# A change to a kernel

A Trainium2 kernel in raw Bass. Each change is traced through the code before it is run; then its result is given, and at the end why.

## The inputs

From the reference program:

~~~python
D_MODEL = 1024
BATCH = 1
SEQ = 1024
DEPTH = 2
DEC_BATCH = 8
DEC_SEQ = 1
PAST_LEN = 1024
PAGE_SIZE = 128
N_A_LAYERS = DEPTH // 2
N_B_LAYERS = DEPTH - N_A_LAYERS
MIX_W = 3 * D_MODEL // 4
MEM_W = D_MODEL - MIX_W
HEAD_DIM = 64
MEM_HEADS = MEM_W // HEAD_DIM
MEM_TOKENS = 256
MLSTM_HEADS = 4
MLSTM_DH = MIX_W // MLSTM_HEADS
MLSTM_CHUNK = 64
NSA_HEADS = MIX_W // HEAD_DIM
NSA_KV_HEADS = 2
NSA_GROUP = NSA_HEADS // NSA_KV_HEADS
CMP_LEN = 32
CMP_STRIDE = 16
CMP_HIDDEN = 128
SLC_BLOCK = 64
N_SELECT = 8
WINDOW = 512
WIN_QBLOCK = 128
SLC_QBLOCK = 64
REL_BUCKETS = 32
REL_MAX_EXACT = 16
REL_MAX_DIST = 128
D_FF = -(-(8 * D_MODEL) // (3 * 256)) * 256
A_COLS = 4 * MIX_W + 2 * MLSTM_HEADS + MEM_W
B_COLS = MIX_W + 3 * NSA_HEADS + MEM_W
KV_COLS = 3 * 2 * NSA_KV_HEADS * HEAD_DIM
EPS = 1e-6
NEG = -1e30
FORCED = 1e6
kernel_name = 'yoco_mlstm_nsa_decode_step'
~~~

The reference program's inputs, by name, type and shape:

~~~text
x_prompt: float32 [1, 1024, 1024]
x_sample: float32 [8, 1, 1024]
state_mlstm_c: float32 [1, 8, 4, 192, 192]
state_mlstm_n: float32 [1, 8, 4, 192]
state_mlstm_m: float32 [1, 8, 4]
cache_mem_kv: float32 [2, 8, 256, 2, 4, 64]
cache_cmp_kv: float32 [80, 128, 2, 2, 64]
cache_slc_kv: float32 [80, 128, 2, 2, 64]
cache_win_kv: float32 [8, 512, 2, 2, 64]
page_table: int32 [8, 8]
mem_prompt: float32 [1, 256, 1024]
g_mix: float32 [2, 1024]
w_in_a: float32 [1, 1024, 3336]
b_if: float32 [1, 8]
g_hnorm: float32 [1, 192]
w_in_b: float32 [1, 1024, 1060]
g_q: float32 [1, 64]
b_gate: float32 [1, 36]
rel_table: float32 [32, 12]
g_kv: float32 [1024]
w_kv: float32 [1024, 768]
g_k_slc: float32 [64]
g_k_win: float32 [64]
g_k_cmp: float32 [64]
cmp_pos: float32 [32, 2, 64]
cmp_w1: float32 [2, 32, 64, 128]
cmp_b1: float32 [2, 128]
cmp_w2: float32 [2, 128, 64]
cmp_b2: float32 [2, 64]
w_mem_kv: float32 [2, 1024, 512]
g_mem_k: float32 [2, 64]
g_mem_q: float32 [2, 64]
w_out: float32 [2, 1024, 1024]
g_ffn: float32 [2, 1024]
w_gu: float32 [2, 1024, 5632]
w_down: float32 [2, 2816, 1024]
~~~

## The kernel

This version passes the check below. Parts that the changes do not touch are left out, as marked.

~~~python
from contextlib import ExitStack
import concourse.bass as bass
from concourse import mybir
import numpy as np
F32 = mybir.dt.float32
F32R = mybir.dt.float32r
I32 = mybir.dt.int32
ALU = mybir.AluOpType
ACT = mybir.ActivationFunctionType
AX = mybir.AxisListType.X
P = 128
DM = 1024
SEQ = 1024
NB = 8
N = SEQ + NB
KC = DM // P
CH = N // 3
MIX = 768
HD = 64
MH = 4
DH = MIX // MH
MEM = 256
NH = 12
FF = 2816
FT = FF // P
# ... lines 26 to 28 left out
NT = SEQ // P
# ... lines 30 to 32 left out
    cols, at = [], 0
# ... lines 34 to 67 left out
    cols, at = [], 0
# ... lines 69 to 87 left out
    R = NB * NH
# ... lines 89 to 100 left out
    at = np.arange(len(d))
# ... lines 102 to 111 left out
def step(nc, A, O, stop=99):
    with ExitStack() as ctx:
        top = [(nc.sbuf_base + 63) // 64 * 64]
        def place(name, shape, dt=F32, at=None):
            size = 4 * int(np.prod(shape[1:]))
            where = top[0] if at is None else at
            if at is None:
                top[0] += (size + 63) // 64 * 64
            return nc.alloc_sbuf_tensor_at(name, list(shape), dt, offset=where)
        def sem(name):
            return ctx.enter_context(nc.semaphore(name))
        xT = place("xT", [P, KC, N])
        x_end = top[0]
# ... lines 125 to 131 stand in the diff
        gain = place("gain", [P, A["gain"].shape[1]])
        mem_kT = place("mem_kT", [P, 2, 2, MEM])
# ... lines 134 to 137 left out
        arena = top[0]
        arena_end = nc.sbuf_usable_end
        mix = place("mix", [P, KC, N], at=arena)
        a2 = arena + 4 * KC * N
# ... lines 142 to 148 left out
        hid_hi = place("hid_hi", [P, 8, N], F32R, at=arena)
        hid_lo = place("hid_lo", [P, 8, N], F32R, at=arena + 32 * N)
# ... lines 151 to 153 left out
        ps = ctx.enter_context(nc.psum_tensor("ps", [P, 8, 512], F32))
# ... lines 155 to 159 left out
        con_in = sem("con_in")
        w_in = [sem("w_in0"), sem("w_in1")]
        w_hi_ready, w_lo_ready = sem("w_hi_ready"), sem("w_lo_ready")
        tile_done = sem("tile_done")
        tile_free = sem("tile_free")
        hid_ready = sem("hid_ready")
        fence_s = sem("fence")
        out_s = sem("out_s")
        outs = [0]
        def fence(eng, n):
            eng.drain()
            eng.sem_inc(fence_s, 1)
            eng.wait_ge(fence_s, 3 * n)
        segs, t = {}, 0
# ... lines 174 to 185 left out
        def ffn_segs(l):
            at = 0
            for q in range(3):
                k0, k1 = FCUT[q], FCUT[q + 1]
                seg(f"gu{l}{q}", 2 * (k1 - k0), 8, f"w_gu{l}", 2 * k0)
                seg(f"dn{l}{q}", 8, k1 - k0, f"w_dn{l}{q}", 0)
        ffn_segs(0)
        seg("kv", 6, 8, "w_kv", 0)
        seg("b_q", 9, 8, "w_b", 0)
# ... lines 195 to 205 stand in the diff
            else:
                rest = range(n)
            for i in rest:
                body(i, T0 + i, (T0 + i) % 2, i // 2)
        def load_seg(sp, name):
            _, _, kk, src, at = segs[name]
            def body(i, T, slot, j):
                if not (isinstance(T, int) and T < 2):
                    sp.wait_ge(w_lo_ready, T - 1)
                sp.dma_start(w_raw[:, slot, 0:kk * P], A[src][i + at]).then_inc(w_in[slot], 16)
# ... lines 216 to 233 left out
        def seg_act(act, name, evac=None, first=False, chain=True):
            T0, n, kk = segs[name][:3]
            if first:
                split_hi(act, T0, T0 % 2, kk)
            def body(i, T, slot, j):
                nk = kk_after(name, i)
                if nk and (chain or not (isinstance(i, int) and i == n - 1)):
                    split_hi(act, T + 1, 1 - slot, nk)
                if evac:
                    evac(i, T, slot, j)
            tiles(act, name, body)
        def seg_dve(dve, name, evac=None, first=False, chain=True):
            T0, n, kk = segs[name][:3]
            if first:
                split_lo(dve, T0, T0 % 2, kk)
            def body(i, T, slot, j):
                nk = kk_after(name, i)
                if nk and (chain or not (isinstance(i, int) and i == n - 1)):
                    split_lo(dve, T + 1, 1 - slot, nk)
# ... lines 253 to 259 stand in the diff
                pe.wait_ge(w_lo_ready, T + 1)
# ... lines 261 to 266 stand in the diff
                                           a[:, k, c * cut:(c + 1) * cut],
# ... lines 268 to 274 stand in the diff
            return ap.rearrange("p (c t) -> p c t", c=3)
        n_sq, n_add, n_ss, n_rt, n_h, n_hi = (sem(x) for x in ("n_sq", "n_add", "n_ss", "n_rt", "n_h", "n_hi"))
        def norm_act(act, k, x_ready=None):
# ... lines 278 to 285 left out
            act.activation(three(n_r[:, :]), acc(0), ACT.Sqrt, bias=eps_c[:, 0:1], scale=1.0 / DM).then_inc(n_rt, 1)
            for c in range(KC):
                act.wait_ge(n_h, 8 * k + c + 1)
                act.activation(h_hi[:, c, :], n_t[:, c % 2, :], ACT.Copy).then_inc(n_hi, 1)
# ... lines 290 to 315 left out
        s_hi = sem("s_hi")
        s_n = [0]
        def split_act(act, base, src, n):
            for c in range(KC):
                act.activation(h_hi[:, c, 0:n], src[:, c, 0:n], ACT.Copy).then_inc(s_hi, 1)
        def split_dve(dve, base, src, n):
            for c in range(KC):
                dve.wait_ge(s_hi, base + c + 1)
                dve.tensor_tensor(h_lo[:, c, 0:n], src[:, c, 0:n], h_hi[:, c, 0:n].bitcast(F32), ALU.subtract)
        ld = sem("ld")
        m_ev, m_tr, m_tv = sem("m_ev"), sem("m_tr"), sem("m_tv")
        hn_sq, hn_ss, hn_rt, hn_o = sem("hn_sq"), sem("hn_ss"), sem("hn_rt"), sem("hn_o")
        hn_base = {"pe": 0, "act": 0, "dve": 0}
        def hnorm_act(act, src, n, cut, ncut, sq, rt):
# ... lines 330 to 336 left out
            for t in range(n):
                if t >= 2:
                    act.wait_ge(hn_o, b + t - 1)
                act.activation(sq[:, t % 2, 0:cut * ncut], src(t), ACT.Square).then_inc(hn_sq, 1)
# ... lines 341 to 366 left out
        def mem_sp(sp):
            sp.dma_start(con[:, :], A["con"]).then_inc(con_in, 16)
            sp.dma_start(gain[:, :], A["gain"]).then_inc(con_in, 16)
            sp.dma_start(mix[:, :, 0:256], A["memT"]).then_inc(ld, 16)
            load_seg(sp, "mem")
            sp.dma_start(xT[:, :, :], A["xT"]).then_inc(ld, 16)
        def mem_act(act):
# ... lines 374 to 388 left out
            for t in range(8):
                l, j = t // 4, t % 4
                act.dma_start(O["o_mem"][t], mem_kT[:, l, j, :] if j < 2 else mix[:, t, 256:512]).then_inc(out_s, 16)
# ... lines 392 to 401 left out
        def mem_pe(pe):
# ... lines 403 to 406 left out
            for l in range(2):
                for pair in range(2):
# ... lines 409 to 412 left out
                                          mix[:, 4 * l + 2 + pair, 256 + m * P:256 + (m + 1) * P], C("ident"))
# ... lines 414 to 420 stand in the diff
        v_tr, v_cp = sem("v_tr"), sem("v_cp")
        def proj_a_act(act):
            def to(buf, off=0, scale=None):
                def evac(i, T, slot, j):
                    act.wait_ge(tile_done, T + 1)
                    if scale is None:
# ... lines 427 to 432 left out
            act.activation(vsT[:, :, :], kT[:, :, SEQ:N], ACT.Copy).then_inc(a_ev, 1)
# ... lines 434 to 449 left out
        def proj_a_dve(dve):
            seg_dve(dve, "a_v", None, first=True)
            def turned(i, T, slot):
                for half in range(2):
                    dve.wait_ge(v_tr, 2 * i + half + 1)
                    for p0, n, h, c0 in v_heads(i):
                        ins = dve.tensor_copy(
                            v_ext[:, 4 * half:4 * half + 4, h, c0:c0 + n],
                            ps[:, 6 + half, :].rearrange("p (s d) -> p s d", s=4)[:, :, p0:p0 + n])
                    ins.then_inc(v_cp, 1)
            T0 = segs["a_q"][0]
# ... lines 461 to 467 left out
        def proj_a_pe(pe):
            seg_pe(pe, "a_v")
            pe.wait_ge(a_ev, 1)
            T0 = segs["a_q"][0]
# ... lines 472 to 495 left out
        at = [wk_at + 8 * N]
        def work(name, shape, dt=F32):
            size = (4 * int(np.prod(shape[1:])) + 31) // 32 * 32
            t = place(name, shape, dt, at=at[0])
            at[0] += size
            return t
# ... lines 502 to 507 left out
        acol = work("acol", [P, NT, MH])
        wcol = work("wcol", [P, MH, NT])
        nMT = work("nMT", [P, MH])
        dg = work("dg", [4, 4])
        m_out = work("m_out", [4, 1 + NB])
        sm_in = work("sm_in", [4, NB])
        sm = work("sm", [4, 3 * NB])
        sm_t = work("sm_t", [4, NB])
# ... lines 516 to 522 stand in the diff
        m_x, m_sq, m_d2, m_var, m_r, m_o = (sem(x) for x in ("m_x", "m_sq", "m_d2", "m_var", "m_r", "m_o"))
        R0, R1, R2 = gz, rows0, rows1
        one = lambda p0, n: con[p0:p0 + n, _C["ones"][0]:_C["ones"][0] + 1]
        def gates_act(act):
# ... lines 527 to 543 left out
            act.dma_start(O["o_m"], m_out[:, :]).then_inc(out_s, 16)
# ... lines 545 to 724 left out
        c_t, c_k, c_c, c_e = sem("c_t"), sem("c_k"), sem("c_c"), sem("c_e")
# ... lines 726 to 755 left out
        def state_act(act):
            for h in range(MH):
                act.wait_ge(c_c, h + 1)
                act.activation(c_out[:, h, 0, :], ps[:, 3, 0:DH + 1], ACT.Copy)
                act.activation(c_out[0:64, h, 1, :], ps[0:64, 4, 0:DH + 1], ACT.Copy).then_inc(c_e, 1)
            act.wait_ge(c_e, MH)
            act.dma_start(O["o_cb"], c_out[:, :, 0, :]).then_inc(out_s, 16)
            act.dma_start(O["o_cs"], c_out[0:64, :, 1, :]).then_inc(out_s, 16)
# ... lines 764 to 770 stand in the diff
        nb_ = work("nb_", [P, MH, NB])
        ns_ = work("ns_", [P, 2, NB])
        kwb = work("kwb", [P, MH, NB])
        kws = work("kws", [P, 2, NB])
        num = work("num", [P, 2, MH * NB])
        nsq = work("nsq", [P, 2, MH * NB])
        den2 = work("den2", [P, MH * NB])
# ... lines 778 to 798 stand in the diff
                tl, p0, r = parts(h)[q]
                if q == 0:
# ... lines 801 to 803 left out
                    for qq, (tt, pp, rr) in enumerate(parts(h)):
                        idt = con[pp:pp + rr, _C["ident"][0] + pp:_C["ident"][0] + pp + rr]
                        c0 = P * qq
# ... lines 807 to 811 left out
                if n:
                    pe.wait_ge(cs_w, n)
                for b in range(4):
                    mm = pe.matmul(ps[p0:p0 + r, b, 0:2 * DH], k_s[:, P * q:P * q + r], vdiag[:, 2 * b:2 * b + 2, :],
                                   start=True, stop=True)
                mm.then_inc(e_kv, 1)
                pe.wait_ge(cs_w, n + 1)
                for b in range(NB):
# ... lines 820 to 826 stand in the diff
            for h in range(MH):
# ... lines 828 to 832 left out
        def samples_act(act):
            for n in range(8):
                h, q = n // 2, n % 2
                _, p0, r = parts(h)[q]
                if q == 0:
                    act.wait_ge(e_t, h + 1)
                    if h:
# ... lines 840 to 847 stand in the diff
            act.activation(s_rr[:, :], s_rr[:, :], ACT.Ln)
            act.drain()
            act.activation(s_rr[:, :], s_rr[:, :], ACT.Exp, scale=-0.5).then_inc(e_g, 1)
            act.dma_start(O["o_nb"], nb_[:, :, :]).then_inc(out_s, 16)
# ... lines 852 to 861 stand in the diff
            dve.tensor_tensor(nb_[:, :, :], nb_[:, :, :], dec, ALU.mult)
            for r in range(2):
# ... lines 864 to 866 left out
                dve.tensor_tensor(ns_[rows], ns_[rows], dec[rows, r::2, :], ALU.mult)
            dve.drain()
            dve.tensor_tensor(nb_[:, :, :], nb_[:, :, :], kwb[:, :, :], ALU.add)
# ... lines 870 to 874 left out
            for n in range(8):
                h, q = n // 2, n % 2
                tl, p0, r = parts(h)[q]
                if q == 0:
                    dve.wait_ge(e_t, h + 1)
                    dve.tensor_scalar(vw_s[:, :], ps[0:NB, 7, 0:DH], wT[:, h:h + 1], None, ALU.mult)
                    dve.drain()
                    if h:
# ... lines 883 to 894 stand in the diff
            for e, w in ((0, P), (1, 64)):
# ... lines 896 to 920 left out
        og_s = sem("og_s")
# ... lines 922 to 940 left out
        ma_pt = place("ma_pt", [P, 8, P], at=b2 + 8192)
# ... lines 942 to 944 left out
        (ma_ld, ma_s, ma_m, ma_e, ma_n, ma_t, ma_c, ma_pv, ma_o, ma_z) = (
            sem(x) for x in ("ma_ld", "ma_s", "ma_m", "ma_e", "ma_n", "ma_t", "ma_c", "ma_pv", "ma_o", "ma_z"))
        U = NT + 1
        def mem_load(sp, l):
            sp.dma_start(mk_s[:, :, :, :], A["c_mk"][l]).then_inc(ma_ld, 16)
            sp.dma_start(mv_s[:, :, :, :], A["c_mv"][l]).then_inc(ma_ld, 16)
        def attend_pe(pe, l):
            base = l * U
            def scores(i):
                if i >= 2:
                    pe.wait_ge(ma_e, base + i - 1)
                if i < NT:
                    for h in range(MH):
                        p0 = 64 * (h % 2)
                        mm = pe.matmul(ps[:, 2 * (i % 2) + h % 2, (h // 2) * MEM:(h // 2 + 1) * MEM],
                                       mix[p0:p0 + 64, 6 + h // 2, i * P:(i + 1) * P], mem_kT[p0:p0 + 64, l, h // 2, :],
                                       start=True, stop=True)
                else:
                    pe.wait_ge(ma_z, l + 1)
                    pe.wait_ge(ma_ld, 32 * (l + 1))
                    for j in range(2):
                        for b in range(NB):
# ... lines 967 to 976 stand in the diff
                if i < NT:
# ... lines 978 to 981 left out
                else:
# ... lines 983 to 988 stand in the diff
                if i < NT:
                    for h in range(MH):
                        p0 = 64 * (h % 2)
                        for m in range(2):
                            mm = pe.matmul(ps[p0:p0 + 64, 6 + i % 2, (h // 2) * P:(h // 2 + 1) * P],
                                           mem_v[:, l, m, h * HD:(h + 1) * HD], ma_pt[:, 2 * h + m, :],
                                           start=(m == 0), stop=(m == 1))
                else:
                    for j in range(2):
                        for b in range(NB):
                            for m in range(2):
                                mm = pe.matmul(ps[:, 6 + i % 2, 32 * j + 4 * b:32 * j + 4 * b + 4],
# ... lines 1001 to 1010 stand in the diff
                    ins = act.activation(ma_p[0:rows, i % 2, h, :], ps[0:rows, 2 * (i % 2) + h % 2, (h // 2) * MEM:(h // 2 + 1) * MEM],
# ... lines 1012 to 1028 stand in the diff
                                   ACT.Copy).then_inc(ma_o, 1)
                else:
                    for h in range(MH):
                        p0, j = 64 * (h % 2), h // 2
# ... lines 1033 to 1038 stand in the diff
            dve.drain()
            for h in range(MH):
                p0, j = 64 * (h % 2), h // 2
                q2 = qz[:, j, :, :].rearrange("p b c -> p (b c)")
                dve.tensor_copy(q2[p0:p0 + 64, h:h + 36 * (NB - 1) + 1:36], mix[p0:p0 + 64, 6 + j, SEQ:N])
            dve.drain()
            dve.sem_inc(ma_z, 1)
            def maxes(i):
                dve.wait_ge(ma_s, base + i + 1)
                rows, hs = (P, MH) if i < NT else (32, 1)
                src = (ps[:, 2 * (i % 2):2 * (i % 2) + 2, :].rearrange("p a (h m) -> p (a h) m", h=2) if i < NT
                       else ps[0:32, 2 * (i % 2), 0:MEM].unsqueeze(1))
                dve.tensor_reduce(ma_f[0:rows, 0, i % 2, 0:hs], src, AX, ALU.max)
# ... lines 1052 to 1061 stand in the diff
                dve.drain()
                for h in range(hs):
                    c = (h % 2) * 2 + h // 2
# ... lines 1065 to 1070 stand in the diff
                if i < NT:
# ... lines 1072 to 1077 stand in the diff
                dve.tensor_tensor(three(xT[:, i, :]), three(xT[:, i, :]), acc(slot), ALU.add).then_inc(tile_free, 1)
            seg_dve(dve, name, evac, first, chain)
        f_h = sem("f_h")
        f_n = {"act": 0, "dve": 0, "pe": 0}
        def ffn_act(act, l):
            for q in range(3):
                name = f"gu{l}{q}"
                T0, n = segs[name][:2]
                base = f_n["act"]
                def evac(i, T, slot, j, par=T0 % 2):
# ... lines 1088 to 1091 left out
                    else:
                        act.wait_ge(tile_free, T + 1)
                        act.activation(hid_hi[:, j, :], f_t[:, :], ACT.Copy).then_inc(f_h, 1)
# ... lines 1095 to 1097 left out
        def ffn_dve(dve, l):
            for q in range(3):
                name = f"gu{l}{q}"
                T0, n = segs[name][:2]
                base = f_n["dve"]
                def evac(i, T, slot, j, base=base, par=T0 % 2):
# ... lines 1104 to 1109 left out
                    dve.wait_ge(f_h, j + (base + 1))
                    dve.tensor_tensor(hid_lo[:, j, :], f_t[:, :], hid_hi[:, j, :].bitcast(F32),
                                      ALU.subtract).then_inc(hid_ready, 1)
                seg_dve(dve, name, evac, first=(q == 0))
                f_n["dve"] += n // 2
                add_x(dve, f"dn{l}{q}", chain=(q < 2))
        def ffn_pe(pe, l):
# ... lines 1117 to 1124 stand in the diff
            size = (4 * int(np.prod(shape[1:])) + 31) // 32 * 32
            t = place(name, shape, dt, at=at[0])
            at[0] += size
            return t
        k_at = [a2]
        kk = pack(k_at, "kk", [80, 2, 2, SEQ])
        vv = pack(k_at, "vv", [P, 2, NT, P])
# ... lines 1132 to 1164 left out
        kv_e = sem("kv_e")
        b_ld, b_pe, b_ac, b_dm, b_br = sem("b_ld"), sem("b_pe"), sem("b_ac"), sem("b_dm"), sem("b_br")
        kv_t, kv_c = sem("kv_t"), sem("kv_c")
# ... lines 1168 to 1172 left out
        def bias_sp(sp):
            sp.dma_start(oh[:, :], A["oh"]).then_inc(b_ld, 16)
            sp.dma_start(tab[0:32, :], A["table"]).then_inc(b_ld, 16)
            sp.dma_start(anti[:, :], A["anti"]).then_inc(b_ld, 16)
            for br in range(2):
                for g in range(2):
                    sp.dma_start(kk[64:80, br, g, :], A["blocks"]).then_inc(b_ld, 16)
# ... lines 1180 to 1209 left out
        def keys_act(act):
            tl = lambda t: mix[:, 2 + 2 * t, :]
# ... lines 1212 to 1218 left out
            act.dma_start(O["o_kv"], mix[:, 0:6, :]).then_inc(out_s, 16)
# ... lines 1220 to 1226 left out
        def keys_dve(dve):
            tl = lambda t: mix[:, 2 + 2 * t, :]
# ... lines 1229 to 1240 left out
        z_ld, z_pg = sem("z_ld"), [sem("z_pg0"), sem("z_pg1")]
        z_x, z_t, z_h, z_g, z_o, z_oc, z_pe0, z_hb = (sem(x) for x in ("z_x", "z_t", "z_h", "z_g", "z_o", "z_oc", "z_pe0", "z_hb"))
        z_u, z_th, z_n, z_n2, z_nt, z_nc = (sem(x) for x in ("z_u", "z_th", "z_n", "z_n2", "z_nt", "z_nc"))
        def cmp_sp(sp):
            sp.dma_start(w1[:, :, :, :], A["w1"]).then_inc(z_ld, 16)
            sp.dma_start(w2[:, :, :], A["w2"]).then_inc(z_ld, 16)
            sp.dma_start(posT[:, :, :], A["posT"]).then_inc(z_ld, 16)
            sp.dma_start(b2r[:, :], A["b2r"]).then_inc(z_ld, 16)
            sp.dma_start(gkr[:, :], A["gkr"]).then_inc(z_ld, 16)
            sp.dma_start(pt_s[:, :], A["pt"]).then_inc(b_dm, 16)
            sp.wait_ge(b_dm, 48)
            for b in range(NB):
                if b >= 2:
                    sp.wait_ge(z_t, 4 * (b - 1))
                for pg in range(8):
                    v = sp.value_load(pt_s[0:1, b * 8 + pg:b * 8 + pg + 1], min_val=0, max_val=A["cmp"].shape[0] - 1)
                    sp.dma_start(pages[64 * (pg % 2):64 * (pg % 2) + 64, b % 2, pg // 2, :], A["cmp"][v]).then_inc(z_pg[b % 2], 16)
        def cmp_pe(pe):
# ... lines 1259 to 1263 left out
            def turn(s):
                pe.wait_ge(z_pg[(s - 1) % 2], 16 * 8 * ((s - 1) // 2 + 1))
                for c in range(2):
                    for g in range(2):
                        k = 4 * (s - 1) + 2 * c + g
                        if k >= 2:
                            pe.wait_ge(z_x, 4 + k - 1)
                        for q in range(4):
                            o = (2 * c + g) * P
                            mm = pe.transpose(ps[:, k % 2, q * P:(q + 1) * P], pages[:, (s - 1) % 2, q, o:o + P], C("ident"))
                        mm.then_inc(z_t, 1)
# ... lines 1275 to 1429 left out
        (j_s, j_m, j_e, j_n, j_t, j_4, j_5, j_v, j_o) = (sem(x) for x in (
            "j_s", "j_m", "j_e", "j_n", "j_t", "j_4", "j_5", "j_v", "j_o"))
        (u_q, u_s, u_x, u_e, u_k, u_mt, u_m, u_t) = (sem(x) for x in (
            "u_q", "u_s", "u_x", "u_e", "u_k", "u_mt", "u_m", "u_t"))
        ga_s, ga_t, ga_c, c2_ld = sem("ga_s"), sem("ga_t"), sem("ga_c"), sem("c2_ld")
# ... lines 1435 to 1438 left out
        def gates1_pe(pe):
            for s in range(NT):
                pe.transpose(ps[:, 6, s * 36:(s + 1) * 36], g_raw[:, s * P:(s + 1) * P], C("ident", 36, 0, 36))
            pe.transpose(ps[0:NB, 7, 0:36], g_raw[:, SEQ:N], C("ident", 36, 0, 36)).then_inc(ga_t, 1)
# ... lines 1443 to 1517 left out
            dve.tensor_tensor(rk[:, 0, :], rk[:, 0, :], K2("before"), ALU.mult)
# ... lines 1519 to 1546 left out
        def nsa_pe(pe):
            def scores(n):
                u, z, br = job(n)
                g, i, _ = unit(u)
                if n >= 2:
                    pe.wait_ge(j_e, n - 1)
                pe.wait_ge(u_m, u + 1)
                r = 64 if br else 80
                k0 = first_key(n) * P
                nk = nkt(n) * P
                for c in range(0, nk, 512):
                    w = min(512, nk - c)
                    mm = pe.matmul(ps[:, 2 * (n % 2) + c // 512, 0:w], qs[0:r, u % 2, z, :],
                                   kk[0:r, br, g, k0 + c:k0 + c + w], start=True, stop=True)
                mm.then_inc(j_s, 1)
            def turn(n):
                pe.wait_ge(j_n, n + 1)
                pe.wait_ge(j_4, uses4[("J", n)])
                if nkt(n) > 4:
                    pe.wait_ge(j_5, uses5[("J", n)])
                for t in range(nkt(n)):
                    mm = pe.transpose(ps[:, 4 + t // 4, (t % 4) * P:(t % 4 + 1) * P], pj[:, n % 2, t * P:(t + 1) * P], C("ident"))
                mm.then_inc(j_t, 1)
            def values(n):
                u, z, br = job(n)
                g, i, w = unit(u)
                p0 = 64 * (z % 2)
                o = ps[p0:p0 + 64, 6, (z // 2) * P:(z // 2 + 1) * P]
                if n % 12 == 0 and u:
                    pe.wait_ge(j_o, u)
                if n % 12 == 0:
                    pe.wait_ge(j_4, uses4[("D", u)] + 1)
                    pe.wait_ge(j_5, uses5[("D", u)] + 1)
                if not br:
                    pe.matmul(o, cvp[0:w, g * HD:(g + 1) * HD], pct[0:w, u % 2, z, :], start=True, stop=False,
                              skip_group_check=True)
                pe.wait_ge(j_4, uses4[("J", n)] + 1)
                if nkt(n) > 4:
                    pe.wait_ge(j_5, uses5[("J", n)] + 1)
                for t in range(nkt(n)):
                    mm = pe.matmul(o, vv[:, br, first_key(n) + t, g * HD:(g + 1) * HD], pt[:, n % 2, t, :],
                                   start=False, stop=(br == 1 and t == nkt(n) - 1), skip_group_check=True)
                mm.then_inc(j_v, 1)
# ... lines 1590 to 1605 left out
        def nsa_act(act):
            def exps(n):
                act.wait_ge(j_m, n + 1)
                if n >= 2:
                    act.wait_ge(j_t, n - 1)
                nk = nkt(n) * P
                src = ps[:, 2 * (n % 2):2 * (n % 2) + 2, :].rearrange("p a k -> p (a k)")[:, 0:nk]
                act.activation(pj[:, n % 2, 0:nk], src, ACT.Exp, bias=jf[:, n % 2, 0:1],
                               accum_out=jf[:, n % 2, 1:2]).then_inc(j_e, 1)
# ... lines 1615 to 1617 left out
            def turned(n):
                act.wait_ge(j_t, n + 1)
                if n >= 2:
                    act.wait_ge(j_v, n - 1)
                m = min(4, nkt(n))
                act.activation(pt[:, n % 2, 0:m, :], ps[:, 4, 0:m * P].rearrange("p (m t) -> p m t", m=m),
                               ACT.Copy).then_inc(j_4, 1)
# ... lines 1625 to 1647 left out
        def nsa_dve(dve):
            def maxes(n):
                u, z, br = job(n)
                g, i, _ = unit(u)
                dve.wait_ge(j_s, n + 1)
                nk = nkt(n) * P
                s = ps[:, 2 * (n % 2):2 * (n % 2) + 2, :].rearrange("p a k -> p (a k)")
                w = min(256, nk)
                dve.tensor_tensor(s[:, nk - w:nk], s[:, nk - w:nk], bias[:, 6 * g + z, 256 - w:256], ALU.add)
                if br and i >= 4:
                    dve.tensor_tensor(s[:, 0:P], s[:, 0:P], K2("edge"), ALU.add)
                dve.drain()
                dve.tensor_reduce(jf[:, n % 2, 0:1], s[:, 0:nk], AX, ALU.max, negate=True).then_inc(j_m, 1)
            def norm(n):
                u, z, br = job(n)
                g, i, _ = unit(u)
                nk = nkt(n) * P
                dve.wait_ge(j_e, n + 1)
                dve.reciprocal(jf[:, n % 2, 2:3], jf[:, n % 2, 1:2])
                dve.drain()
                dve.tensor_scalar(pj[:, n % 2, 0:nk], pj[:, n % 2, 0:nk], jf[:, n % 2, 2:3],
                                  gt[:, i, 12 * (1 + br) + 6 * g + z:12 * (1 + br) + 6 * g + z + 1],
                                  ALU.mult, ALU.mult).then_inc(j_n, 1)
# ... lines 1671 to 1673 left out
            def turned(n):
                if nkt(n) > 4:
                    dve.wait_ge(j_t, n + 1)
                    if n >= 2:
                        dve.wait_ge(j_v, n - 1)
                    m = nkt(n) - 4
                    dve.tensor_copy(pt[:, n % 2, 4:4 + m, :],
                                    ps[:, 5, 0:m * P].rearrange("p (m t) -> p m t", m=m)).then_inc(j_5, 1)
            maxes(0)
            maxes(1)
            for n in range(JOBS):
# ... lines 1685 to 1690 left out
                if n + 2 < JOBS:
                    maxes(n + 2)
# ... lines 1693 to 1696 left out
                        C_dve(dve, u)
            turned(JOBS - 1)
# ... lines 1699 to 1705 stand in the diff
        pt2 = pack(s_at, "pt2", [1, 64], I32)
        sp_ = pack(s_at, "sp_", [R, 1602])
        spt = pack(s_at, "spt", [P, 12, R])
        spc = pack(s_at, "spc", [64, R])
        pnd = pack(s_at, "pnd", [NB, 2, R])
        vnw = pack(s_at, "vnw", [NB, 2, P])
        dgn = pack(s_at, "dgn", [R, 2, R])
        sfm = pack(s_at, "sfm", [R, 3, 8])
        gts = pack(s_at, "gts", [R, 40])
        szs = pack(s_at, "szs", [R, 72])
        ims = pack(s_at, "ims", [R, 4, 17])
        rks = pack(s_at, "rks", [R, 2, 289])
        pass
# ... lines 1719 to 1725 stand in the diff
        y_q, y_s, y_c, y_ce, y_g, y_gs, y_m, y_e, y_p, y_n, y_nc, y_x = (sem(x) for x in (
            "y_q", "y_s", "y_c", "y_ce", "y_g", "y_gs", "y_m", "y_e", "y_p", "y_n", "y_nc", "y_x"))
        def snsa_sp(sp):
            sp.dma_start(pt2[:, :], A["pt"]).then_inc(y_ld, 16)
            sp.wait_ge(y_ld, 16)
            sp.dma_start(tabr[0:32, :].rearrange("p (b h) -> p b h", b=NB), A["table8"]).then_inc(y_ld, 16)
            sp.dma_start(ohs[:, :], A["ohs"]).then_inc(y_ld, 16)
            for b in range(NB):
# ... lines 1734 to 1742 stand in the diff
            pe.wait_ge(y_ld, 48)
            pe.wait_ge(y_q, 1)
            for b in range(NB):
                pe.matmul(ps[0:R, 0, 0:64], qz12[:, b, :], ck_s[:, b, :], start=(b == 0), stop=False)
            pe.matmul(ps[0:R, 0, 0:64], tabr[:, :], ohs[:, 0:64], start=False, stop=True)
            for br in range(2):
                for b in range(NB):
                    pe.matmul(ps[0:R, 0, 64 + br:65 + br], qz12[:, b, :], kvn[:, 2 + 2 * br, b:b + 1], start=(b == 0), stop=False)
# ... lines 1751 to 1755 left out
            mm.then_inc(y_g, 1)
            for b in range(NB):
# ... lines 1758 to 1765 stand in the diff
            pe.wait_ge(y_ce, 1)
            pe.matmul(ps[0:R, 7, 0:64], K2("groups", R), sp_[:, 0:64], start=True, stop=True).then_inc(y_gs, 1)
# ... lines 1768 to 1771 left out
            for t in range(12):
                c0 = 64 + t * P if t < 8 else 1089 + (t - 8) * P
# ... lines 1774 to 1780 stand in the diff
                pe.matmul(o, cv_s[:, b, :], spc[:, cols], start=True, stop=False)
# ... lines 1782 to 1788 stand in the diff
            act.wait_ge(y_q, 1)
# ... lines 1790 to 1795 left out
            for br in range(2):
                act.wait_ge(y_m, 2 + br)
                c0, n = (64, 1025) if br == 0 else (1090, 512)
# ... lines 1799 to 1904 left out
        sw_o = sem("sw_o")
        block = ctx.enter_context(nc.Block())
        @block.sync
        def _(sp):
# ... lines 1909 to 1912 left out
            sp.dma_start(sm_in[:, :], A["m0"]).then_inc(ml_ld, 16)
# ... lines 1914 to 1930 left out
            sp.dma_start(c2[:, :], A["con2"]).then_inc(c2_ld, 16)
# ... lines 1932 to 1939 left out
            sp.dma_start(O["o_win"], A["win"].rearrange("b r c -> b (r c)")).then_inc(sw_o, 16)
            sp.wait_ge(fence_s, 3 * 28)
            sp.dma_start(O["o_y"], xT[:, :, :]).then_inc(sw_o, 16)
# ... lines 1943 to 2130 left out
    cols, at = [], 0
# ... lines 2132 to 2162 left out
def lay(w, tiles, kk=KC):
# ... lines 2164 to 2168 left out
def lay_inputs(x):
# ... lines 2170 to 2182 left out
    for l in range(2):
        d[f"w_o{l}"] = lay(x["w_out"][l], KC)
        gu = x["w_gu"][l].reshape(DM, 2, FT, P).transpose(0, 2, 1, 3).reshape(DM, 2 * FF)
# ... lines 2186 to 2193 left out
    cut = lambda a, h: (a[:, h, :P], a[:, h, P:]) if h % 2 == 0 else (a[:, h, 64:], a[:, h, :64])
# ... lines 2195 to 2217 left out
    d["b2r"] = np.broadcast_to(x["cmp_b2"][:, None, :], (2, 2, HD)).reshape(1, 256)
    d["gkr"] = np.broadcast_to(x["g_k_cmp"][None, :], (64, HD))
# ... lines 2220 to 2227 stand in the diff
    d["win"] = x["cache_win_kv"].reshape(NB, 512, 256)
    return {k: np.ascontiguousarray(v) for k, v in d.items()}
_OUT = {"o_mem": (8, P, MEM), "o_m": (4, 9), "o_cb": (P, MH, DH + 1), "o_cs": (64, MH, DH + 1),
        "o_scb": (MH, P, NB * DH), "o_scs": (MH, 64, NB * DH), "o_nb": (P, MH, NB), "o_ns": (P, 2, NB),
        "o_kv": (P, 6, N), "o_win": (NB, 512 * 256), "o_y": (P, KC, N)}
def assemble(r):
    def state(cb, cs, h):
# ... lines 2235 to 2251 left out
    return tuple(np.ascontiguousarray(a) for a in out)
def kernel(**inputs):
# ... lines 2254 to 2257 left out
    A = {k: nc.dram_tensor(k, v.shape, mybir.dt.from_np(v.dtype), kind="ExternalInput").ap() for k, v in arrays.items()}
    O = {k: nc.dram_tensor(k, s, F32, kind="ExternalOutput").ap() for k, s in _OUT.items()}
# ... lines 2260 to 2262 left out
~~~

## The check

Each version is built for the chip and then run in the instruction-level simulator with its race detector on. The run must end, and the outputs must be finite and agree with the reference within bounds. A version can fail by a data race, a semaphore race, a deadlock, NaN or inf, wrong values, a read of memory that it has not written, or a refusal by the build. The simulator fills memory that was never written with NaN and refuses most reads of bytes that still belong to an earlier tile.

## Change 1, to the kernel above

~~~diff
--- before.py
+++ after.py
@@ -125,7 +125,7 @@
         h_hi = place("h_hi", [P, KC, N], F32R)
         h_lo = place("h_lo", [P, KC, N], F32R)
         w_raw = place("w_raw", [P, 2, DM])
-        w_at = top[0]
+        w_hi_at = top[0]
         w_hi = place("w_hi", [P, 2, DM], F32R)
         w_lo = place("w_lo", [P, 2, DM], F32R)
         con = place("con", [P, A["con"].shape[1]])
@@ -195,11 +195,14 @@
         seg("out1", 8, 8, "w_o1", 0)
         ffn_segs(1)
         order = list(segs)
-        def tiles(eng, name, body):
+        def tiles(eng, name, body, peel=False):
             T0, n = segs[name][:2]
             if n >= 6 and T0 > 1:
                 pairs = (n - 1) // 2
-                with eng.Fori(0, pairs) as j:
+                if peel:
+                    for i in range(2):
+                        body(i, T0 + i, (T0 + i) % 2, 0)
+                with eng.Fori(1 if peel else 0, pairs) as j:
                     for b in range(2):
                         body(j * 2 + b, j * 2 + (T0 + b), (T0 + b) % 2, j)
                 rest = range(2 * pairs, n)
@@ -253,7 +256,7 @@
                 if evac:
                     evac(i, T, slot, j)
             tiles(dve, name, body)
-        def seg_pe(pe, name, a_hi=h_hi, a_lo=h_lo, cut=CH, nch=3):
+        def seg_pe(pe, name, a_hi=h_hi, a_lo=h_lo, cut=CH, nch=3, ready=None):
             T0, n, kk = segs[name][:3]
             def body(i, T, slot, j):
                 pe.wait_ge(w_hi_ready, T + 1)
@@ -261,6 +264,8 @@
                 if not (isinstance(T, int) and T < 2):
                     pe.wait_ge(tile_free, T - 1)
                 for k in range(kk):
+                    if ready and isinstance(i, int) and i == 0:
+                        pe.wait_ge(*ready(k))
                     for w, a in ((w_hi, a_hi), (w_hi, a_lo), (w_lo, a_hi)):
                         for c in range(nch):
                             mm = pe.matmul(ps[:, 3 * slot + c, 0:cut], w[:, slot, k * P:(k + 1) * P],
@@ -268,7 +273,7 @@
                                            start=(k == 0 and w is w_hi and a is a_hi),
                                            stop=(k == kk - 1 and w is w_lo))
                 mm.then_inc(tile_done, 1)
-            tiles(pe, name, body)
+            tiles(pe, name, body, peel=ready is not None)
         def acc(slot):
             return ps[:, 3 * slot:3 * slot + 3, 0:CH]
         def three(ap):
@@ -414,7 +419,7 @@
                     mm.then_inc(m_tr, 1)
             hnorm_pe(pe, 4, 256, 1, hm_sq)
         s_lo = sem("s_lo")
-        wk_at = w_at - 8 * DM
+        wk_at = w_hi_at - 8 * DM
         rows0 = place("rows0", [36, N], at=wk_at)
         rows1 = place("rows1", [36, N], at=wk_at + 4 * N)
         a_ev = sem("a_ev")
@@ -516,7 +521,7 @@
         smb = work("smb", [P, MH, 3 * NB])
         wT = work("wT", [NB, MH])
         pass
-        assert at[0] <= w_at + 16 * DM
+        assert at[0] <= w_hi_at + 16 * DM
         gr_a, gr_d, gr_p = sem("gr_a"), sem("gr_d"), sem("gr_p")
         ml_ld = sem("ml_ld")
         m_nm, m_l, m_s, m_d, m_w, m_p, m_pv = (sem(x) for x in ("m_nm", "m_l", "m_s", "m_d", "m_w", "m_p", "m_pv"))
@@ -764,7 +769,9 @@
             outs[0] += 2
             act.wait_ge(out_s, 16 * outs[0])
         at[0] = wk_at
-        cs = work("cs", [P, 2, NB * DH])
+        cs_a = work("cs_a", [P, 2, NB * DH])
+        cs_b = place("cs_b", [P, 2, NB * DH], at=a2 + 24 * N)
+        cs = [cs_a[:, 0, :], cs_a[:, 1, :], cs_b[:, 0, :], cs_b[:, 1, :]]
         vdiag = work("vdiag", [NB, NB, DH])
         k_s = work("k_s", [NB, DH])
         vw_s = work("vw_s", [NB, DH])
@@ -778,21 +785,22 @@
         s_rr = work("s_rr", [P, MH * NB])
         pass
         assert at[0] <= wk_at + 8 * N + 14 * 1024
-        cs_in, cs_w, cs_o = sem("cs_in"), sem("cs_w"), [sem("cs_o0"), sem("cs_o1")]
+        cs_in, cs_w = [sem(f"cs_in{b}") for b in range(4)], sem("cs_w")
+        cs_o, n_in = [sem(f"cs_o{b}") for b in range(4)], sem("n_in")
         e_t, e_k, e_v, e_kv, e_q, e_f, e_g = (sem(x) for x in ("e_t", "e_k", "e_v", "e_kv", "e_q", "e_f", "e_g"))
         def cpart(n):
             h, q = n // 2, n % 2
             return parts(h)[q]
         def samples_sp(sp):
             sp.wait_ge(fence_s, 3 * 4)
-            sp.dma_start(nb_[:, :, :], A["n_b"]).then_inc(cs_in, 16)
-            sp.dma_start(ns_[:, :, :], A["n_s"]).then_inc(cs_in, 16)
+            sp.dma_start(nb_[:, :, :], A["n_b"]).then_inc(n_in, 16)
+            sp.dma_start(ns_[:, :, :], A["n_s"]).then_inc(n_in, 16)
             for n in range(8):
                 _, p0, r = cpart(n)
-                if n >= 2:
-                    sp.wait_ge(cs_o[n % 2], 16 * (n // 2))
-                sp.wait_ge(cs_in, 32 + 16 * n)
-                sp.dma_start(cs[p0:p0 + r, n % 2, :], A["c_b" if n % 2 == 0 else "c_s"][n // 2]).then_inc(cs_in, 16)
+                if n >= 4:
+                    sp.wait_ge(cs_o[n % 4], 16)
+                    sp.wait_ge(e_q, n - 3)
+                sp.dma_start(cs[n % 4][p0:p0 + r, :], A["c_b" if n % 2 == 0 else "c_s"][n // 2]).then_inc(cs_in[n % 4], 16)
         def samples_pe(pe):
             for n in range(8):
                 h, q = n // 2, n % 2
@@ -820,7 +828,7 @@
                     for e, c0, w in ((0, 0, P), (1, P, 64)):
                         col = q * MH * NB + h * NB + b
                         mm = pe.matmul(ps[0:w, 5 + e, col:col + 1],
-                                       cs[p0:p0 + r, n % 2, b * DH + c0:b * DH + c0 + w], mix[p0:p0 + r, tl, SEQ + b:SEQ + b + 1],
+                                       cs[n % 4][p0:p0 + r, b * DH + c0:b * DH + c0 + w], mix[p0:p0 + r, tl, SEQ + b:SEQ + b + 1],
                                        start=True, stop=True)
                 mm.then_inc(e_q, 1)
             pe.wait_ge(e_f, 1)
@@ -840,8 +848,7 @@
                         act.wait_ge(e_kv, 2 * h)
                     act.activation(k_s[:, :], ps[0:NB, 4, 0:DH], ACT.Copy).then_inc(e_k, 1)
                 act.wait_ge(cs_w, n + 1)
-                act.wait_ge(e_q, n + 1)
-                act.dma_start(O["o_scb" if q == 0 else "o_scs"][h], cs[p0:p0 + r, n % 2, :]).then_inc(cs_o[n % 2], 16)
+                act.dma_start(O["o_scb" if q == 0 else "o_scs"][h], cs[n % 4][p0:p0 + r, :]).then_inc(cs_o[n % 4], 16)
             act.wait_ge(e_g, 1)
             act.activation(den2[:, :], ps[:, 0, 0:MH * NB], ACT.Square).then_inc(e_g, 1)
             act.wait_ge(e_f, 2)
@@ -852,10 +859,10 @@
             act.dma_start(O["o_ns"], ns_[:, :, :]).then_inc(out_s, 16)
             outs[0] += 2
             act.wait_ge(out_s, 16 * outs[0])
-            for b in range(2):
-                act.wait_ge(cs_o[b], 16 * 4)
+            for b in range(4):
+                act.wait_ge(cs_o[b], 16 * 2)
         def samples_dve(dve):
-            dve.wait_ge(cs_in, 32)
+            dve.wait_ge(n_in, 32)
             kB = kT[:, :, SEQ:N].rearrange("p (j r) b -> p j r b", r=3)
             qB = mix[:, 0:6, SEQ:N].rearrange("p (j r) b -> p j r b", r=3)
             w_, dec, em = smb[:, :, 0:NB], smb[:, :, NB:2 * NB], smb[:, :, 2 * NB:]
@@ -883,12 +890,12 @@
                         dve.wait_ge(e_kv, 2 * h)
                     dve.tensor_tensor(vdiag[:, :, :], vw_s[:, :].unsqueeze(1).to_broadcast([NB, NB, DH]),
                                       C("eye8", NB).unsqueeze(2).to_broadcast([NB, NB, DH]), ALU.mult).then_inc(e_v, 1)
-                dve.wait_ge(cs_in, 32 + 16 * (n + 1))
-                c3 = cs[p0:p0 + r, n % 2, :].rearrange("p (b e) -> p b e", b=NB)
+                dve.wait_ge(cs_in[n % 4], 16 * (n // 4 + 1))
+                c3 = cs[n % 4][p0:p0 + r, :].rearrange("p (b e) -> p b e", b=NB)
                 dve.tensor_tensor(c3, c3, dec[p0:p0 + r, h, :].unsqueeze(2).to_broadcast([r, NB, DH]), ALU.mult)
                 dve.drain()
                 dve.wait_ge(e_kv, n + 1)
-                c4 = cs[p0:p0 + r, n % 2, :].rearrange("p (b e) -> p b e", b=4)
+                c4 = cs[n % 4][p0:p0 + r, :].rearrange("p (b e) -> p b e", b=4)
                 dve.tensor_tensor(c4, c4, ps[p0:p0 + r, 0:4, 0:2 * DH], ALU.add).then_inc(cs_w, 1)
             dve.wait_ge(e_q, 8)
             X = MH * NB
@@ -967,10 +974,7 @@
                             mm = pe.matmul(ps[0:32, 2 * (i % 2), 0:MEM], qz[:, j, b, :], mk_s[:, b, j, :],
                                            start=(j == 0 and b == 0), stop=(j == 1 and b == NB - 1))
                 mm.then_inc(ma_s, 1)
-            scores(0)
-            for i in range(U):
-                if i + 1 < U:
-                    scores(i + 1)
+            def turn(i):
                 pe.wait_ge(ma_n, base + i + 1)
                 if i:
                     pe.wait_ge(ma_c, 2 * (base + i))
@@ -983,6 +987,7 @@
                     for m in range(2):
                         mm = pe.transpose(ps[:, 4 + m, 0:32], ma_p[0:32, i % 2, 0, m * P:(m + 1) * P], C("ident", 32, 0, 32))
                 mm.then_inc(ma_t, 1)
+            def values(i):
                 pe.wait_ge(ma_c, 2 * (base + i + 1))
                 if i >= 2:
                     pe.wait_ge(ma_o, base + i - 1)
@@ -1001,10 +1006,21 @@
                                                mv_s[:, b, m, j * P:(j + 1) * P], ma_pt[:, m, 4 * b:4 * b + 4],
                                                start=(m == 0), stop=(m == 1))
                 mm.then_inc(ma_pv, 1)
+            scores(0)
+            scores(1)
+            for i in range(U):
+                if i + 2 < U:
+                    scores(i + 2)
+                turn(i)
+                if i:
+                    values(i - 1)
+            values(U - 1)
         def attend_act(act, l):
             base = l * U
             def exps(i):
                 act.wait_ge(ma_m, base + i + 1)
+                if i >= 2:
+                    act.wait_ge(ma_t, base + i - 1)
                 rows, hs = (P, MH) if i < NT else (32, 1)
                 for h in range(hs):
                     c = (h % 2) * 2 + h // 2
@@ -1012,17 +1028,15 @@
                                          ACT.Exp, bias=ma_f[0:rows, 1, i % 2, c:c + 1], scale=0.125,
                                          accum_out=ma_f[0:rows, 2, i % 2, c:c + 1])
                 ins.then_inc(ma_e, 1)
-            exps(0)
-            for i in range(U):
-                if i + 1 < U:
-                    exps(i + 1)
+            def turned(i):
                 act.wait_ge(ma_t, base + i + 1)
                 if i:
                     act.wait_ge(ma_pv, base + i)
-                if i < NT:
-                    act.activation(ma_pt[:, 0:4, :], ps[:, 4, :].rearrange("p (m t) -> p m t", m=4), ACT.Copy).then_inc(ma_c, 1)
-                else:
-                    act.activation(ma_pt[:, 0, 0:32], ps[:, 4, 0:32], ACT.Copy).then_inc(ma_c, 1)
+                n = P if i < NT else 32
+                t = 4 if i < NT else 1
+                act.activation(ma_pt[:, 0:t, 0:n], ps[:, 4, 0:t * n].rearrange("p (m t) -> p m t", m=t),
+                               ACT.Copy).then_inc(ma_c, 1)
+            def outputs(i):
                 act.wait_ge(ma_pv, base + i + 1)
                 if i < NT:
                     act.activation(mix[:, 6:8, i * P:(i + 1) * P], ps[:, 6 + i % 2, 0:256].rearrange("p (j t) -> p j t", j=2),
@@ -1033,6 +1047,17 @@
                         ins = act.activation(mix[p0:p0 + 64, 6 + j, SEQ:N],
                                              ps[p0:p0 + 64, 6 + i % 2, 32 * j + h:32 * j + 32:4], ACT.Copy)
                     ins.then_inc(ma_o, 1)
+            exps(0)
+            for i in range(U):
+                if i:
+                    turned(i - 1)
+                if i >= 2:
+                    outputs(i - 2)
+                if i + 1 < U:
+                    exps(i + 1)
+            turned(U - 1)
+            outputs(U - 2)
+            outputs(U - 1)
         def attend_dve(dve, l):
             base = l * U
             dve.memset(qz[:, :, :, :], 0.0)
@@ -1052,10 +1077,7 @@
                 dve.drain()
                 dve.tensor_scalar(ma_f[0:rows, 1, i % 2, 0:hs], ma_f[0:rows, 0, i % 2, 0:hs], -0.125, None,
                                   ALU.mult).then_inc(ma_m, 1)
-            maxes(0)
-            for i in range(U):
-                if i + 1 < U:
-                    maxes(i + 1)
+            def norm(i):
                 rows, hs = (P, MH) if i < NT else (32, 1)
                 dve.wait_ge(ma_e, base + i + 1)
                 dve.reciprocal(ma_f[0:rows, 3, i % 2, 0:hs], ma_f[0:rows, 2, i % 2, 0:hs])
@@ -1065,6 +1087,7 @@
                     ins = dve.tensor_scalar(ma_p[0:rows, i % 2, h, :], ma_p[0:rows, i % 2, h, :],
                                             ma_f[0:rows, 3, i % 2, c:c + 1], None, ALU.mult)
                 ins.then_inc(ma_n, 1)
+            def turned(i):
                 dve.wait_ge(ma_t, base + i + 1)
                 if i:
                     dve.wait_ge(ma_pv, base + i)
@@ -1072,6 +1095,15 @@
                     dve.tensor_copy(ma_pt[:, 4:8, :], ps[:, 5, :].rearrange("p (m t) -> p m t", m=4)).then_inc(ma_c, 1)
                 else:
                     dve.tensor_copy(ma_pt[:, 1, 0:32], ps[:, 5, 0:32]).then_inc(ma_c, 1)
+            maxes(0)
+            maxes(1)
+            for i in range(U):
+                norm(i)
+                if i:
+                    turned(i - 1)
+                if i + 2 < U:
+                    maxes(i + 2)
+            turned(U - 1)
         def add_x(dve, name, first=False, chain=True, inc=None):
             def evac(i, T, slot, j):
                 dve.wait_ge(tile_done, T + 1)
@@ -1117,8 +1149,8 @@
             for q in range(3):
                 seg_pe(pe, f"gu{l}{q}")
                 f_n["pe"] += segs[f"gu{l}{q}"][1] // 2
-                pe.wait_ge(hid_ready, f_n["pe"])
-                seg_pe(pe, f"dn{l}{q}", hid_hi, hid_lo)
+                n = segs[f"gu{l}{q}"][1] // 2
+                seg_pe(pe, f"dn{l}{q}", hid_hi, hid_lo, ready=lambda k, f=f_n["pe"] - n: (hid_ready, f + k + 1))
         h_at = x_end
         h_end = h_at + 8 * KC * N
         def pack(at, name, shape, dt=F32):
@@ -1699,7 +1731,8 @@
         R = NB * NH
         s_at = [h_at + ((4 * A["con2"].shape[1] + 31) // 32 * 32)]
         gt2 = pack(s_at, "gt2", [NB, 36])
-        vs_s = pack(s_at, "vs_s", [P, NB, 8, P])
+        vs_at = s_at[0]
+        s_at[0] += 4 * NB * 8 * P
         qz12 = pack(s_at, "qz12", [P, NB, R])
         tabr = pack(s_at, "tabr", [33, R])
         ohs = pack(s_at, "ohs", [33, 256])
@@ -1719,7 +1752,14 @@
         assert s_at[0] <= h_end
         t_at = [a2]
         vs_w = pack(t_at, "vs_w", [P, NB, 4, P])
-        kTb = pack(t_at, "kTb", [P, 2, SEQ])
+        both = place("both", [P, (arena_end - vs_at) // 4], at=vs_at)
+        def v_of(b, pg):
+            return (b * 8 + pg) * P
+        def k_of(b, pg):
+            return (w_hi_at - vs_at) // 4 + (b % 2) * SEQ + pg * P
+        def page_to(b, pg):
+            to_v, to_k = v_of(b, pg), k_of(b, pg)
+            return both[:, to_v:to_v + 2 * (to_k - to_v)].rearrange("p (a s) -> p a s", a=2)[:, :, 0:P]
         kTw = pack(t_at, "kTw", [P, 2, 512])
         assert t_at[0] <= a2 + 4 * (4 * SEQ + 2 * NT * P + NH * 256)
         y_ld, y_k, y_v, y_w = sem("y_ld"), [sem("y_k0"), sem("y_k1")], sem("y_v"), [sem("y_w0"), sem("y_w1")]
@@ -1734,9 +1774,8 @@
                 if b >= 2:
                     sp.wait_ge(y_s, b - 1)
                 for pg in range(8):
-                    v = sp.value_load(pt2[0:1, b * 8 + pg:b * 8 + pg + 1], min_val=0, max_val=A["slc_k"].shape[0] - 1)
-                    sp.dma_start(kTb[:, b % 2, pg * P:(pg + 1) * P], A["slc_k"][v]).then_inc(y_k[b % 2], 16)
-                    sp.dma_start(vs_s[:, b, pg, :], A["slc_v"][v]).then_inc(y_v, 16)
+                    v = sp.value_load(pt2[0:1, b * 8 + pg:b * 8 + pg + 1], min_val=0, max_val=A["slc"].shape[0] - 1)
+                    sp.dma_start(page_to(b, pg), A["slc"][v]).then_inc(y_k[b % 2], 16)
                 sp.dma_start(kTw[:, b % 2, :], A["win_k"][b]).then_inc(y_w[b % 2], 16)
                 sp.dma_start(vs_w[:, b, :, :], A["win_v"][b]).then_inc(y_v, 16)
         def snsa_pe(pe):
@@ -1758,8 +1797,8 @@
                 pe.wait_ge(y_k[b % 2], 16 * 8 * (b // 2 + 1))
                 pe.wait_ge(y_w[b % 2], 16 * (b // 2 + 1))
                 last = b == NB - 1
-                pe.matmul(ps[0:R, 1, :], qz12[:, b, :], kTb[:, b % 2, 0:512], start=(b == 0), stop=last)
-                pe.matmul(ps[0:R, 2, :], qz12[:, b, :], kTb[:, b % 2, 512:], start=(b == 0), stop=False)
+                pe.matmul(ps[0:R, 1, :], qz12[:, b, :], both[:, k_of(b, 0):k_of(b, 4)], start=(b == 0), stop=last)
+                pe.matmul(ps[0:R, 2, :], qz12[:, b, :], both[:, k_of(b, 4):k_of(b, 4) + 512], start=(b == 0), stop=False)
                 pe.matmul(ps[0:R, 3, :], qz12[:, b, :], kTw[:, b % 2, :], start=(b == 0), stop=False).then_inc(y_s, 1)
             pe.matmul(ps[0:R, 2, 384:512], tabr[:, :], ohs[:, 64:192], start=False, stop=True)
             pe.matmul(ps[0:R, 3, 384:512], tabr[:, :], ohs[:, 64:192], start=False, stop=True).then_inc(y_s, 1)
@@ -1774,7 +1813,7 @@
                 mm = pe.transpose(ps[:, 5 + t // 4, (t % 4) * R:(t % 4 + 1) * R], sp_[:, c0:c0 + P], C("ident", R, 0, R))
             mm.then_inc(y_n, 1)
             pe.wait_ge(y_nc, 1)
-            pe.wait_ge(y_v, 16 * NB * 9)
+            pe.wait_ge(y_v, 16 * NB)
             for b in range(NB):
                 o = ps[:, 0, b * NH:(b + 1) * NH]
                 cols = slice(b * NH, (b + 1) * NH)
@@ -1782,7 +1821,7 @@
                 for br in range(2):
                     pe.matmul(o, vnw[:, br, :], pnd[:, br, cols], start=False, stop=False)
                 for t in range(12):
-                    v = vs_s[:, b, t, :] if t < 8 else vs_w[:, b, t - 8, :]
+                    v = both[:, v_of(b, t):v_of(b, t) + P] if t < 8 else vs_w[:, b, t - 8, :]
                     mm = pe.matmul(o, v, spt[:, t, cols], start=False, stop=(t == 11))
             mm.then_inc(y_x, 1)
         def snsa_act(act):
@@ -2220,8 +2259,7 @@
     d["pt"] = x["page_table"].reshape(1, NB * 8)
     d["cmp"] = x["cache_cmp_kv"].reshape(-1, 64, 2, 4, HD).transpose(0, 1, 3, 2, 4).reshape(-1, 64, 512)
     sl = x["cache_slc_kv"].reshape(-1, P, 2, P)
-    d["slc_k"] = sl[:, :, 0].transpose(0, 2, 1)
-    d["slc_v"] = sl[:, :, 1]
+    d["slc"] = np.stack([sl[:, :, 1], sl[:, :, 0].transpose(0, 2, 1)], 2)
     wn = x["cache_win_kv"].reshape(NB, 512, 2, P)
     d["win_k"] = wn[:, :, 0].transpose(0, 2, 1)
     d["win_v"] = wn[:, :, 1].reshape(NB, 4, P, P).transpose(0, 2, 1, 3)
~~~

### Trace

1. Hunks in order.
- `w_at` is renamed `w_hi_at` (three uses).
- `tiles` gains `peel`; `seg_pe` gains `ready`, a wait per k on tile 0.
- `cs` becomes four slots (`cs_a`, new `cs_b` at `a2 + 24 * N`); `cs_in` and `cs_o` become four semaphores each; `n_in` is new.
- `samples_sp` waits `cs_o[n % 4]` and `e_q`; `samples_act` loses its `e_q` wait; the final waits change.
- `attend_pe` is split into `scores`, `turn`, `values` with a new order; banks 0 to 7; `ma_s, ma_e, ma_n, ma_t, ma_c, ma_pv, ma_o`.
- `attend_act` is split into `exps`, `turned`, `outputs`; `exps` gains a `ma_t` wait; new order.
- `attend_dve` is split into `maxes`, `norm`, `turned`; new order.
- `ffn_pe` waits `hid_ready` per k.
- `vs_s` and `kTb` are replaced by views of `both`; one DMA per page; the `y_v` target becomes `16 * NB`; host array `slc`.

2. ScalarE order in `attend_act`, layer 0, base = 0, U = 9. Before the loop: `exps(0)`.
- i = 0: no `turned`, no `outputs`, `exps(1)`.
- i = 1: `turned(0)`, `exps(2)`.
- i = 2: `turned(1)`, `outputs(0)`, `exps(3)`.
- i = 7: `turned(6)`, `outputs(5)`, `exps(8)`; i = 8: `turned(7)`, `outputs(6)`; the tail covers the rest.

3. TensorE order: `scores(0)`, `scores(1)`; i = 0: `scores(2)`, `turn(0)`; i = 1: `scores(3)`, `turn(1)`, `values(0)`; i = 2: `scores(4)`, `turn(2)`, `values(1)`. VectorE order: `maxes(0)`, `maxes(1)`; i = 0: `norm(0)`, `maxes(2)`; i = 1: `norm(1)`, `turned(0)`, `maxes(3)`; i = 2: `norm(2)`, `turned(1)`, `maxes(4)`.

4. First trip by hand. `scores(0)`, `scores(1)` take `ma_s` to 2. `maxes(0)`, `maxes(1)` take `ma_m` to 2. `exps(0)`, `exps(1)` take `ma_e` to 2. `scores(2)` waits `ma_e >= 1`, met; `ma_s` = 3. `norm(0)` waits `ma_e >= 1`; `ma_n` = 1. `turn(0)` waits `ma_n >= 1`; `ma_t` = 1. `maxes(2)`: `ma_m` = 3. Does `maxes(2)` overwrite the bias slot 0 while `exps(0)` reads it? `norm(0)` stands before it and waits `ma_e >= 1`, so no. ScalarE `turned(0)` waits `ma_t >= 1` and adds 1 to `ma_c`; `exps(2)` waits `ma_m >= 3`, `ma_t >= 1`; `ma_e` = 3. This trip completes.

5. Second trip. `scores(3)` waits `ma_e >= base + i - 1` = 2, met; `ma_s` = 4. `norm(1)`: `ma_n` = 2; VectorE `turned(0)` brings `ma_c` to 2; `maxes(3)`: `ma_m` = 4. `turn(1)` waits `ma_n >= 2` and `pe.wait_ge(ma_c, 2 * (base + i))` = 2, both met; `ma_t` = 2. `values(0)` waits `ma_c >= 2`; `ma_pv` = 1.

6. Third trip: does anything wait on an instruction queued behind itself? TensorE `scores(4)` waits `ma_e >= 3`, given by `exps(2)`; `ma_s` = 5. ScalarE `turned(1)` waits `ma_t >= 2` and `act.wait_ge(ma_pv, base + i)` = 1, met by `values(0)`; `ma_c` = 3. `outputs(0)` waits `ma_pv >= 1`; `exps(3)` waits `ma_m >= 4`, `ma_t >= 2`; `ma_e` = 4. VectorE `norm(2)`: `ma_n` = 3; `turned(1)`: `ma_c` = 4; `maxes(4)`: `ma_m` = 5. `turn(2)` waits `ma_n >= 3`, `ma_c >= 4`; `ma_t` = 3. `values(1)` waits `ma_c >= 4`; `ma_pv` = 2. The pattern repeats with each index raised by one. At the end `turn(8)` needs `ma_c >= 16`, from both `turned(7)`, which need `ma_t >= 8` and `ma_pv >= 7`; `values(6)` is issued on trip 7. No cycle forms.

7. `ma_c` has two incrementing engines: can a mix of increments meet a wait early? `values(i)` waits `2(i+1)`; any `turned(i+1)` waits `ma_pv >= i+1`, which only `values(i)` gives. `turn(i)` waits `2i`; `turned(i)` needs `ma_t >= i+1` from `turn(i)`. Each count is therefore exact. `ma_pt` is rewritten by `turned(i+1)` only after `values(i)`; bank `6 + i % 2` is guarded by `ma_o >= i - 1`.

8. `ma_p` and `ma_f` slots. `exps(i)` overwrites `ma_p[:, i % 2]` after `ma_t >= i - 1`, the completion of `turn(i-2)`, which itself waited `norm(i-2)`; the sum slot `ma_f[.., 2, ..]` is covered by the same chain. `scores(i+2)` overwrites the banks of `scores(i)` after `exps(i)`, which waited `maxes(i)`. `maxes(i+2)` is issued after `norm(i)`. The `outputs(i)` write to `mix[:, 6:8, i*P:]` follows `scores(i)` through the chain. For i = 8 `turned` copies `ps[:, 4, 0:32]` to `ma_pt[:, 0:1, 0:32]`, the old bytes.

9. Samples. Slot n % 4: the load n >= 4 waits `cs_o[n % 4] >= 16` (store n-4 done) and `e_q >= n - 3` (TensorE read n-4 done). One load is in flight per `cs_in` semaphore; VectorE waits 16, then 32. The removed `e_q` wait separated two reads and, through `cs_o`, ordered the reload after TensorE's read; the new `e_q` wait on SP now gives the latter. Final `cs_o` = 32 each. `cs_b` spans 2·8·192·4 = 12288 bytes from `a2 + 24768`; the tensors placed there (lines 142 to 153) are left out.

10. FFN. `gu` has `2 * (k1 - k0)` tiles, `dn` has kk = k1 - k0, so `f + k + 1` ends at the old total. With n = 8: pairs = 3, peeled 0, 1; `Fori(1, 3)` gives 2 to 5; rest 6, 7. Tile 0 is a Python int, so all k waits are issued and later tiles follow them.

11. The `both` tensor. The K pages go to `k_of` = `(w_hi_at - vs_at) // 4 + (b % 2) * 1024 + pg * 128`, 2048 words = 8192 bytes, exactly `w_hi`. `vs_at` lies in the `h_hi` region, below `w_hi_at`. The slice in `page_to` ends at `2 * to_k - to_v`. Layout from `h_at`: `h_hi` and `h_lo` take 66048 bytes, `w_raw` 8192, so `w_hi_at - vs_at` is below 74240 bytes and the slice ends at most about 157 KB past `vs_at`. With `xT` at 33024 bytes this is near 190 KB less the `con2` width and plus the base, within `arena_end` even for about 208 KiB usable. The source `slc[v]` is [128, 2, 128], values first, matching a = 0 to `to_v`. `y_k` counts 8 DMAs per b as before; `y_v` counts 8 window loads = `16 * NB`. The value pages are covered by the `y_k` waits earlier on TensorE.

12. Is `w_hi` free while `snsa_sp` fills it? Earlier matmuls read `w_hi`, and `split_hi` for segment `out1` writes it. If `b_q` is run with `chain=True`, the split of tile 0 of `out1` into `w_hi` is queued before this phase; the `seg_act` call for `b_q` is left out. The mLSTM `work` area already spills over `w_hi` under an assert, which shows phases that break the chain, but that does not settle this phase. A second point: `both` is declared F32 and `w_hi` F32R at the same addresses; both matmul operands here are F32, so the operand is legal. Every byte read through `both` is first written through `both`.

13. Weighing. The reordered attention closes on every traced wait, and the sample ring and FFN counts agree. The riskiest new access is the K-page DMA into `w_hi`'s bytes: reuse between batches is closed by `sp.wait_ge(y_s, b - 1)`, while its order against the weight pipeline and the placement of `cs_b` lie in omitted lines. No printed line produces a fault, so the forecast is a pass, with a data race as the main alternative.

Verdict before the run: it passes the check (chance of passing: 66 in 100).

### Result

The version passed the check.

## Why change 1 passed

A near version read memory that it had not written, or went out of bounds:

~~~text
RuntimeError: Attempt to read data for sbuf tensor kTb_177 (id: 134) accessed memory that's potentially conflicting with
  - both_178 (line 120, 
~~~

From that version to this one:

~~~diff
--- before.py
+++ after.py
@@ -1733,5 +1733,5 @@
         gt2 = pack(s_at, "gt2", [NB, 36])
         vs_at = s_at[0]
-        vs_s = pack(s_at, "vs_s", [P, NB, 8, P])
+        s_at[0] += 4 * NB * 8 * P
         qz12 = pack(s_at, "qz12", [P, NB, R])
         tabr = pack(s_at, "tabr", [33, R])
@@ -1753,8 +1753,11 @@
         t_at = [a2]
         vs_w = pack(t_at, "vs_w", [P, NB, 4, P])
-        kTb = place("kTb", [P, 2, SEQ], at=w_hi_at)
         both = place("both", [P, (arena_end - vs_at) // 4], at=vs_at)
+        def v_of(b, pg):
+            return (b * 8 + pg) * P
+        def k_of(b, pg):
+            return (w_hi_at - vs_at) // 4 + (b % 2) * SEQ + pg * P
         def page_to(b, pg):
-            to_v, to_k = (b * 8 + pg) * P, (w_hi_at - vs_at) // 4 + (b % 2) * SEQ + pg * P
+            to_v, to_k = v_of(b, pg), k_of(b, pg)
             return both[:, to_v:to_v + 2 * (to_k - to_v)].rearrange("p (a s) -> p a s", a=2)[:, :, 0:P]
         kTw = pack(t_at, "kTw", [P, 2, 512])
@@ -1795,6 +1798,6 @@
                 pe.wait_ge(y_w[b % 2], 16 * (b // 2 + 1))
                 last = b == NB - 1
-                pe.matmul(ps[0:R, 1, :], qz12[:, b, :], kTb[:, b % 2, 0:512], start=(b == 0), stop=last)
-                pe.matmul(ps[0:R, 2, :], qz12[:, b, :], kTb[:, b % 2, 512:], start=(b == 0), stop=False)
+                pe.matmul(ps[0:R, 1, :], qz12[:, b, :], both[:, k_of(b, 0):k_of(b, 4)], start=(b == 0), stop=last)
+                pe.matmul(ps[0:R, 2, :], qz12[:, b, :], both[:, k_of(b, 4):k_of(b, 4) + 512], start=(b == 0), stop=False)
                 pe.matmul(ps[0:R, 3, :], qz12[:, b, :], kTw[:, b % 2, :], start=(b == 0), stop=False).then_inc(y_s, 1)
             pe.matmul(ps[0:R, 2, 384:512], tabr[:, :], ohs[:, 64:192], start=False, stop=True)
@@ -1819,5 +1822,5 @@
                     pe.matmul(o, vnw[:, br, :], pnd[:, br, cols], start=False, stop=False)
                 for t in range(12):
-                    v = vs_s[:, b, t, :] if t < 8 else vs_w[:, b, t - 8, :]
+                    v = both[:, v_of(b, t):v_of(b, t) + P] if t < 8 else vs_w[:, b, t - 8, :]
                     mm = pe.matmul(o, v, spt[:, t, cols], start=False, stop=(t == 11))
             mm.then_inc(y_x, 1)
~~~

The change was most exposed in the merged page DMA. `page_to` writes a value page and a key page in one transfer, so its destination has to be a single tensor, `both`, spanning the old `vs_s` area and the bytes of `w_hi`.

The deciding rule comes from the message and the check's description: the simulator tracks which tensor owns the bytes and refuses most reads through a name that does not own them. In the near version the DMA wrote through `both`, while the score matmuls read `kTb[:, b % 2, 0:512]`, a separate tensor placed at `w_hi_at` that nothing wrote under its own name. The message names that pair: a read of `kTb_177` "potentially conflicting with" `both_178`. The later read of `vs_s[:, b, t, :]` has the same form and would likely have been refused next (not run).

This version reads `both[:, k_of(b, 0):k_of(b, 4)]` and `both[:, v_of(b, t):v_of(b, t) + P]`, with the same `v_of` and `k_of` that `page_to` uses, and only reserves the value area with `s_at[0] += 4 * NB * 8 * P`. Writer and reader share name and offsets, and `pe.wait_ge(y_k[b % 2], 16 * 8 * (b // 2 + 1))` orders them. Both versions address the same bytes, so the refusal is likely one of naming, not of chip data (not run on a chip).

The trace in hindsight. The closing line of step 12 decided it: "Every byte read through `both` is first written through `both`", which is what separates this version from the refused one. Step 9 is false on one point: it calls lines 142 to 153 left out, but `hid_hi` and `hid_lo` among them are printed, and `hid_lo` at `arena + 32 * N`, which is `a2`, spans 33024 bytes and so overlaps the first 8256 bytes of `cs_b`. Steps 9, 11 and 12 rested on left-out lines: the other neighbours of `cs_b` and when each is live, the `con2` width, and the calls that fix whether `split_hi` is chained into `out1`. The pass settles these for the simulator: the `page_to` slice stays inside `both`, `cs_b` meets no live tensor, and no weight split collides with the key pages in `w_hi`. Step 13 ranked the order against the weight pipeline as the main risk, whereas the near version broke on the name used for the read.

To carry over. When a DMA is redirected through a wider tensor that aliases fixed SBUF addresses, check that every later read of the data it wrote uses that same tensor and the same offsets, not an older tensor placed at the same address.
